# A change to a kernel

A Trainium2 kernel in raw Bass. Each change is traced through the code before it is run; then its result is given, and at the end why.

## The inputs

From the reference program:

~~~python
D_MODEL = 1024
BATCH = 1
SEQ = 256
DEPTH = 2
CHUNK = 64
HEAD_DIM = 64
D_POOL = D_MODEL // 4
POOL_WINDOWS = (2, 4, 8, 16)
N_POOL_GROUPS = len(POOL_WINDOWS)
POOL_GROUP = D_POOL // N_POOL_GROUPS
D_CHUNK = 3 * D_MODEL // 8
N_CHUNK_HEADS = D_CHUNK // HEAD_DIM
LEFT_CHUNKS = 8
BAND = (LEFT_CHUNKS + 1) * CHUNK
REL_CLIP = 128
D_SB = D_MODEL - D_POOL - D_CHUNK
N_SB_HEADS = D_SB // HEAD_DIM
SB_BLOCK = 128
D_IN = D_POOL + 3 * D_CHUNK + 3 * D_SB
D_FF = ((8 * D_MODEL // 3 + 127) // 128) * 128
N_EXPERTS = 8
TOP_K = 2
D_FF_EXPERT = D_FF
N_DENSE = (DEPTH + 1) // 2
N_MOE = DEPTH // 2
ALPHA = (2.0 * DEPTH) ** 0.25
BETA = (8.0 * DEPTH) ** -0.25
LN_EPS = 1e-5
RMS_EPS = 1e-6
NEG_INF = -1e30
GRID_W = 64
BLOCK = 128
NA_HEADS = 8
NA_ROW_K = 8
NA_COL_K = 16
SW_Q_HEADS = 8
SW_KV_HEADS = 2
SW_WINDOW = 128
DIFF_HEADS = 4
N_BRANCH = 3
BRANCH_W = 512
D_FF_2 = 2816
ROPE_THETA = 10000.0
EPS = 1e-6
NEG = -1e30
A_W = NA_HEADS * HEAD_DIM
B_QW = SW_Q_HEADS * HEAD_DIM
def setup_inputs(seed=0):
    out = dict(first_inputs(seed))
    for name, value in second_inputs(seed + 1).items():
        if name != "x":
            out[name + "_2"] = value
    return out
def setup_inputs(seed=0):
    import zlib
    import numpy as np
    out = dict(_drawn_inputs(seed))
    spreads = {}
    factors = {'pool_scale': 3.155, 'sw_sink_2': 8.0, 'diff_lambda_k1_2': 4.998, 'ffn2_post_g_2': 2.706}
    for name, (base, spread) in spreads.items():
        noise = np.random.default_rng([zlib.crc32(name.encode()), seed]).standard_normal(out[name].shape)
        drawn = base * np.exp(spread * noise) if base else spread * noise
        out[name] = __import__('jax').numpy.asarray(drawn.astype(out[name].dtype))
    for name, factor in factors.items():
        out[name] = (out[name] * factor).astype(out[name].dtype)
    return out
~~~

## The kernel

This version passes the check below. Parts that the changes do not touch are left out, as marked.

~~~python
import math
from contextlib import ExitStack
import numpy as np
import concourse.bass as bass
from concourse import mybir
F32 = mybir.dt.float32
F32R = mybir.dt.float32r
I32 = mybir.dt.int32
BF16 = mybir.dt.bfloat16
ALU = mybir.AluOpType
ACT = mybir.ActivationFunctionType
AX_X = mybir.AxisListType.X
P = 128
D = 1024
S = 256
TT = S // P
# ... lines 17 to 31 left out
D_IN = 2560
# ... lines 33 to 76 left out
    earlier = np.broadcast_to(np.tril(np.ones((8, 8)), -1).reshape(1, 64), (P, 64))
    return {"c_slots": slots.astype(np.float32), "c_masks": masks, "c_rope": rope, "c_pool": pool.astype(np.float32),
            "c_ident": np.eye(P, dtype=np.float32), "c_earlier": np.ascontiguousarray(earlier, dtype=np.float32)}
class Chunk:
    def __init__(self, half, rest):
        self.half, self.rest = half, rest
    def at(self, base):
        return self.half * 2 + (self.rest + base)
    def turns(self, first):
        return self.half + (self.rest // 2 + first)
    def next(self, n=1):
        return Chunk(self.half, self.rest + n)
# ... lines 89 to 94 left out
def program(nc, a, out):
    with ExitStack() as ctx:
        def sb(name, shape, dt=F32):
            return ctx.enter_context(nc.sbuf_tensor(name, shape, dt))
        def sem(name):
            return ctx.enter_context(nc.semaphore(name))
# ... lines 101 to 108 left out
        raw_a = sb("raw_a", [P, 2, 4096])
        hi_a = sb("hi_a", [P, 2, 4096], F32R)
        lo_a = sb("lo_a", [P, 2, 4096], F32R)
# ... lines 112 to 122 left out
        merged = sb("merged", [P, TT, D])
        vec = sb("vec", [P, 2, D])
# ... lines 125 to 129 left out
        ident = sb("ident", [P, P])
        rope = sb("rope", [P, 2, TT, HD])
        pre_g = sb("pre_g", [P, 3 * N_LAYERS * KD])
        stat = sb("stat", [P, 256])
        earlier = sb("earlier", [P, 64])
# ... lines 135 to 142 left out
        ss = stat[:, 0:8]
        rstd = stat[:, 8:16]
# ... lines 145 to 158 left out
        lam_e = stat[:, 126:128]
        nlam = stat[:, 128:129]
        nsink = stat[:, 136:144]
        zcol = stat[:, 144:145]
        chosen = stat[:, 160:176].rearrange("p (t e) -> p t e", t=TT)
        slot_of = stat[:, 176:192].rearrange("p (t e) -> p t e", t=TT)
        most = stat[:, 192:193]
# ... lines 166 to 177 left out
        acc = ctx.enter_context(nc.psum_tensor("acc", [P, 4, 512], F32))
        pp = ctx.enter_context(nc.psum_tensor("pp", [P, TT, 512], F32))
        tp = ctx.enter_context(nc.psum_tensor("tp", [P, 2, 512], F32))
        ext1 = nc.dram_tensor("chunk_bias_rows", [12, 511], F32, kind="Internal").ap()
        na_bias = nc.dram_tensor("na_bias", [NA_HEADS, S, S], F32, kind="Internal").ap()
# ... lines 183 to 189 stand in the diff
        s_ahalf = sem("s_ahalf")
        s_alo = sem("s_alo")
        s_aused = sem("s_aused")
        s_bhi = sem("s_bhi")
# ... lines 194 to 197 left out
        s_ppv = sem("s_ppv")
        s_acc = [sem("s_acc0"), sem("s_acc1")]
# ... lines 200 to 205 left out
        s_rows = sem("s_rows")
# ... lines 207 to 209 left out
        s_ss = sem("s_ss")
# ... lines 211 to 214 left out
        s_dve = sem("s_dve")
# ... lines 216 to 287 left out
        def ffn_walk(eng, experts, a_side, b_side, head, tail):
# ... lines 289 to 315 left out
            tail(Chunk(final_half, 2 * N_FCH - 1), Expert(experts - 1, 1), N_FCH - 1)
# ... lines 317 to 325 left out
        def worked(pieces):
# ... lines 327 to 329 left out
        def halves_in(kind, it):
            before, between, behind, items = HALVES[kind]
            return before + between + behind if it is None else sum(items[it])
        def is_first(e):
            return isinstance(e.index, int) and e.index == 0
        def is_last(e):
            return isinstance(e.index, int) and e.index == N_EXPERTS - 1
        def both(a_side, b_side, c, ea, ja, eb, jb):
            a_side(c.next(), ea, ja)
            b_side(c, eb, jb)
# ... lines 340 to 347 stand in the diff
                if n["a"] >= 2:
                    sp.wait_ge(s_alo, n["a"] - 1)
                for j in range(2):
                    cs = slice(j * w // 2, (j + 1) * w // 2)
                    sp.dma_start(raw_a[:, slot, cs], src[:, cs]).then_inc(s_al[slot], 16)
                n["a"] += 1
            def gate_up(weights, slot, e, j):
                for g in range(2):
                    sp.dma_start(raw_a[:, slot, g * 2048:(g + 1) * 2048],
                                 weights[0][bass.ds(e * P, P), bass.ds(j * 4096 + g * 2048, 2048)]) \
                      .then_inc(s_al[slot], 16)
            def first(weights, j):
                sp.wait_ge(s_alo, n["a"] - 1)
                gate_up(weights, n["a"] % 2, 0, j)
                n["a"] += 1
            def ffn(weights, experts, earlier, ahead=None):
                a0, b0, bu0 = n["a"] - 2, n["b"] - 1, n["bu"]
                if earlier:
                    sp.wait_ge(s_acc[1], earlier)
                def side_a(c, e, j):
                    sp.wait_ge(s_alo, c.at(a0 + 1))
                    gate_up(weights, (a0 + c.rest) % 2, e, j)
                def side_b(c, e, j):
                    slot = (b0 + c.rest) % 2
                    sp.wait_ge(s_bused, c.at(bu0 - 1))
                    sp.dma_start(raw_b[:, slot, :], weights[1][bass.ds(e * P, P), bass.ds(j * 2048, 2048)]) \
                      .then_inc(s_bl[slot], 16)
                def expert(e, half, odd, last):
# ... lines 376 to 379 left out
                    side_a(Chunk(half + 4, odd), e, N_FCH - 1)
                    side_b(Chunk(half + 4, odd), e, N_FCH - 3)
                    if last:
                        n["a"] = a0 + experts * N_FCH
                    for r in range(2):
                        c = Chunk(half + 4, odd + 1 + r)
                        if not last:
                            side_a(c, e + 1, r)
                        elif ahead:
                            ahead(r)
                        side_b(c, e, N_FCH - 2 + r)
                if experts == 1:
                    expert(0, 0, 0, True)
                else:
                    with sp.Fori(0, experts // 2 - 1) as ep:
                        expert(ep * 2, ep * N_FCH, 0, False)
                        expert(ep * 2 + 1, ep * N_FCH + 5, 1, False)
                    expert(experts - 2, (experts // 2 - 1) * N_FCH, 0, False)
                    expert(experts - 1, (experts // 2 - 1) * N_FCH + 5, 1, True)
                n["b"] += experts * N_FCH
                n["bu"] += experts * N_FCH - 1
            dense = (a["ffn_gu"][0], a["ffn_wd"][0])
            moe = (a["moe_gu"], a["moe_wd"])
# ... lines 403 to 409 stand in the diff
                first((dense, moe)[i], 0)
                first((dense, moe)[i], 1)
                if i == 0:
                    ffn(dense, 1, 0, lambda j: weight(wide(a["w_in"][1], 512 * j)))
                else:
                    ffn(moe, N_EXPERTS, 2, lambda j: first(ffn1[0], j))
            for l in range(N_LAYERS):
# ... lines 417 to 428 left out
                sp.wait_ge(s_mixed, 2 * (l + 1))
                ffn(ffn2[l], 1, 5 + 3 * l, (lambda j: first(ffn1[l + 1], j)) if l + 1 < N_LAYERS else None)
            for tt in range(TT):
                sp.wait_ge(s_x, TT * 3 * N_LAYERS + tt + 1)
                sp.dma_start(out[0, tt * P:(tt + 1) * P, :], x[:, tt, :]).then_inc(s_out, 16)
            sp.wait_ge(s_out, 32)
        @block.tensor
        def _(pe):
# ... lines 437 to 453 left out
            def turn_tile(tt, src, rows_at, g_at, lo_at):
                pe.wait_ge(s_rows, rows_at)
# ... lines 456 to 459 left out
            def transpose_rows(src, both_now=False):
                turn_tile(0, src, n["rows"] + 1, n["g"], n["lo"])
                pending.append((1, src, n["rows"] + 2, n["g"] + 2, n["lo"] + 2))
                n["rows"] += 2
                n["g"] += 4
                n["lo"] += 4
                n["uT"] = n["lo"]
                if both_now:
                    second_tile()
                pe.wait_ge(s_tlo, n["uT"] - 2)
# ... lines 470 to 477 left out
            def take_a():
                n["a"] += 1
                pe.wait_ge(s_alo, n["a"])
                return (n["a"] - 1) % 2
            def wait_pp():
                if n["ppa"]:
                    pe.wait_ge(s_ppa, n["ppa"])
                if n["ppv"]:
                    pe.wait_ge(s_ppv, n["ppv"])
            def project_out(kt, width, left_hi, left_lo, chunks):
                pe.wait_ge(s_accfree, n["acc"]) if n["acc"] else None
                for j in range(chunks):
# ... lines 490 to 492 left out
                    for tt in range(TT):
# ... lines 494 to 502 left out
                        if j + 1 == chunks:
                            mm.then_inc(s_acc[tt], 1)
# ... lines 505 to 508 left out
            def gather(e, count):
                pe.wait_ge(s_pick, count)
                one_hot, bank = pick(e.odd), 2 * e.odd
                for tt in range(TT):
                    ts = slice(tt * P, (tt + 1) * P)
                    nc.tensor.transpose(pp[:, 1, ts], one_hot[:, ts].bitcast(F32), ident[:, :])
                for k in range(KD):
                    ks = slice(k * P, (k + 1) * P)
                    for tt in range(TT):
                        for part, src in enumerate((x_hi, x_lo)):
                            mm = nc.tensor.matmul(acc[:, bank + k // 4, (k % 4) * P:(k % 4 + 1) * P],
# ... lines 520 to 523 left out
            def scatter(tt, bank, odd):
                lhs = put(odd)[:, tt * P:(tt + 1) * P]
                for h in range(2):
                    cs = slice(512 * h, 512 * (h + 1))
                    for part, src in enumerate((y_hi, y_lo)):
                        mm = nc.tensor.matmul(acc[:, bank + h, :], lhs, src[:, cs], start=(part == 0),
                                              stop=(part == 1), skip_group_check=True)
                return mm
            def ffn(experts, sparse=False):
                a0, b0, g0, lo0, ppv0 = n["a"], n["b"], n["g"], n["lo"], n["ppv"]
                tiles = 1 if sparse else TT
# ... lines 535 to 549 stand in the diff
                            if k == 4:
                                second_tile()
                            ts = slice(tile * P, (tile + 1) * P)
                            mm = split3(pp[:, tt, :], uT_hi[:, k, ts], uT_lo[:, k, ts], wh[:, :, k, :],
                                        wl[:, :, k, :], k == 0, k == KD - 1)
                        mm.then_inc(s_pp, TT // tiles)
                def turn(c):
                    bank = (g0 + c.rest) % 2
                    pe.wait_ge(s_ppv, c.half * 4 + (2 * c.rest + 2 + ppv0))
                    pe.wait_ge(s_tlo, c.at(lo0 - 1))
                    for kk in range(2):
                        for tt in range(tiles):
                            at = (kk * tiles + tt) * P
                            mm = nc.tensor.transpose(tp[:, bank, at:at + P],
                                                     rows[:, tt, FCH + kk * P:FCH + (kk + 1) * P], ident[:, :])
                    mm.then_inc(s_tps, 1)
# ... lines 566 to 568 left out
                def part(c, kk, tt, e, j):
                    slot = (b0 - 1 + c.rest) % 2
                    first = isinstance(j, int) and j == 0 and kk == 0 and (sparse or is_first(e))
                    last = isinstance(j, int) and j == N_FCH - 1 and kk == 1 and (sparse or experts == 1 or is_last(e))
# ... lines 573 to 576 left out
                    for h in range(2):
                        cs = slice(kk * 1024 + h * 512, kk * 1024 + (h + 1) * 512)
                        mm = split3(acc[:, bank + h, :], hT_hi[:, k, ts], hT_lo[:, k, ts], hb[:, cs],
# ... lines 580 to 586 left out
                    return mm
                def head():
                    if sparse:
                        pe.wait_ge(s_xlo, 1)
# ... lines 591 to 597 stand in the diff
                    if experts == 1 and isinstance(j, int) and j == N_FCH - 2:
                        enter(c)
                        part(c, 0, 0, e, j)
                        turn(c.next())
# ... lines 602 to 605 left out
                    turn(c.next())
                    if not sparse or not isinstance(j, int):
# ... lines 608 to 617 left out
                def tail(c, e, j):
                    if sparse:
                        down(c, e, j).then_inc(s_ylast, 1)
                        pe.wait_ge(s_ylo, experts)
                        pe.wait_ge(s_merged, 2 * experts - 1)
                        scatter(0, 2, e.odd).then_inc(s_acc[0], 1)
                        scatter(1, 0, e.odd).then_inc(s_acc[1], 1)
# ... lines 625 to 627 left out
                    part(c, 1, 0, e, j).then_inc(s_acc[0], 1)
                    if experts == 1:
                        part(Chunk(c.half, c.rest - 1), 1, 1, e, j - 1).then_inc(s_bused, 1)
                    part(c, 0, 1, e, j)
                    part(c, 1, 1, e, j).then_inc(s_acc[1], 1)
# ... lines 633 to 730 left out
            def mixer():
# ... lines 732 to 764 left out
                def turn(src, c0, tt):
                    n["lo"] += 1
                    group([(kk * P, src[:, tt, c0 + kk * P:c0 + (kk + 1) * P]) for kk in range(4)],
                          (s_tlo, n["lo"]), 0)
                    n["g"] += 1
                    n["hT"] = n["lo"]
                def mix(kind, src, before):
# ... lines 772 to 775 left out
                    def item(it, part):
                        if part == 0:
                            if before and it < TT:
                                turn(*before, it)
# ... lines 780 to 789 left out
                pe.wait_ge(s_accfree, n["acc"])
# ... lines 791 to 796 left out
                    piece()
                for tt in range(TT):
                    n["rows"] += 1
                    pe.wait_ge(s_rows, n["rows"])
# ... lines 801 to 815 stand in the diff
                        wait_tile(tt)
                        wh = hi_a[:, slot[0], :].rearrange("p (k n) -> p k n", k=KD)
                        wl = lo_a[:, slot[0], :].rearrange("p (k n) -> p k n", k=KD)
                        ts = slice(tt * P, (tt + 1) * P)
# ... lines 820 to 828 left out
                def out_piece():
                    tt, h = n["out"] // 2, n["out"] % 2
                    if n["out"] == 0:
                        slot[0] = take_a()
# ... lines 833 to 835 left out
                    wh = hi_a[:, slot[0], :].rearrange("p (k n) -> p k n", k=4)
                    wl = lo_a[:, slot[0], :].rearrange("p (k n) -> p k n", k=4)
# ... lines 838 to 844 left out
                def out_rest():
# ... lines 846 to 848 left out
                    for tt in range(TT):
# ... lines 850 to 856 left out
                        mm.then_inc(s_acc[tt], 1)
                    n["acc"] += 1
                def turn(tt, k0, bank):
                    n["rows"] += 1
                    n["lo"] += 1
                    n["g"] += 1
                    turned[tt, k0] = n["lo"]
                    pe.wait_ge(s_rows, n["rows"])
                    src = [t[:, tt, (k0 + kk) * P:(k0 + kk + 1) * P] for kk in range(4)]
                    if bank is not None:
                        group([(kk * P, src[kk]) for kk in range(4)], (s_tlo, n["lo"]), bank)
                        return
                    pe.wait_ge(*fill_free[0])
                    for kk in range(4):
                        mm = nc.tensor.transpose(pp[:, 0, kk * P:(kk + 1) * P], src[kk], ident[:, :])
                    mm.then_inc(s_tps, 1)
                    fill_free[0] = (s_tlo, n["lo"])
# ... lines 874 to 916 left out
                pe.wait_ge(s_accfree, n["acc"]) if n["acc"] else None
# ... lines 918 to 952 left out
            def moe():
                pe.wait_ge(s_crowd, 1)
                full = pe.value_load(crowded[0:1, 0:1], min_val=0, max_val=1)
                start = Tally(n)
                with pe.If(full > 0):
                    ffn(N_EXPERTS)
                n.clear()
# ... lines 960 to 970 stand in the diff
                    moe()
                else:
                    ffn(1)
            for l in range(N_LAYERS):
# ... lines 975 to 978 left out
                transpose_rows(merged)
                project_out(KD, 512, uT_hi, uT_lo, 2)
                transpose_rows(x)
                ffn(1)
# ... lines 983 to 989 stand in the diff
                slot = n["a"] % 2
                landed[slot] += 32
                act.wait_ge(s_al[slot], landed[slot])
                if freed:
                    act.wait_ge(*freed)
                nc.scalar.activation(hi_a[:, slot, :], raw_a[:, slot, :], ACT.Copy).then_inc(s_ahi, 1)
                n["a"] += 1
            def hi_tile(tt, gained=False):
                for g in range(2):
                    n["g"] += 1
                    if gained:
                        n["gained"] += 1
                        act.wait_ge(s_gained, n["gained"])
                        src = pT[:, g, :, :].rearrange("p k s -> p (k s)")
                    else:
                        act.wait_ge(s_tps, n["g"])
                        src = tp[:, (n["g"] - 1) % 2, :]
                    nc.scalar.activation(uT_hi[:, 4 * g:4 * g + 4, tt * P:(tt + 1) * P],
                                         src.rearrange("p (k s) -> p k s", k=4), ACT.Copy).then_inc(s_thi, 1)
            def hi_turned(tt):
                n["g"] += 1
                act.wait_ge(s_tps, n["g"])
                nc.scalar.activation(hT_hi[:, :, tt * P:(tt + 1) * P], tp[:, 0, :].rearrange("p (k s) -> p k s", k=4),
                                     ACT.Copy).then_inc(s_thi, 1)
            def hi_halves(size=4096):
                slot = n["a"] % 2
                landed[slot] += 32
                act.wait_ge(s_al[slot], landed[slot])
                for part in range(2):
                    cs = slice(part * size // 2, (part + 1) * size // 2)
                    nc.scalar.activation(hi_a[:, slot, cs], raw_a[:, slot, cs], ACT.Copy) \
                      .then_inc((s_ahalf, s_ahi)[part], 1)
                n["a"] += 1
# ... lines 1023 to 1058 left out
            def split_y(odd):
                nc.scalar.activation(y_hi[:, :].rearrange("p (h c) -> p h c", h=2), acc[:, 2 * odd:2 * odd + 2, :],
                                     ACT.Copy).then_inc(s_yhi, 1)
            def ffn(experts, final=False, sparse=False, scaled=False):
# ... lines 1063 to 1066 left out
                def hi_next(c, part):
# ... lines 1068 to 1070 left out
                    if part == 0:
                        act.wait_ge(s_al[slot], c.turns(0) * 32 + (base[slot] + 32))
                    cs = slice(part * 2048, (part + 1) * 2048)
                    nc.scalar.activation(hi_a[:, slot, cs], raw_a[:, slot, cs], ACT.Copy) \
                      .then_inc((s_ahalf, s_ahi)[part], 1)
                def silu(c):
                    for tt in range(tiles):
                        act.wait_ge(s_pp, c.half * 4 + (2 * c.rest + tt + 1 + TT - tiles + pp0))
# ... lines 1079 to 1081 left out
                def down_side(c):
# ... lines 1083 to 1085 left out
                    nc.scalar.activation(hT_hi[:, ks, :].rearrange("p k s -> p (k s)"),
                                         tp[:, (g0 + c.rest) % 2, 0:tiles * S], ACT.Copy).then_inc(s_thi, 1)
                    act.wait_ge(s_bl[slot], c.turns(0) * 16 + (base_b[slot] + 16))
                    act.wait_ge(s_bused, c.at(bu0 if sparse else bu0 - 1))
                    nc.scalar.activation((hi_c if slot and not sparse else hi_b)[:, :], raw_b[:, slot, :],
                                         ACT.Copy).then_inc(s_bhi, 1)
                def head():
                    if sparse:
                        nc.scalar.activation(x_hi[:, :, :], x[:, :, :], ACT.Copy).then_inc(s_xhi, 1)
# ... lines 1095 to 1127 left out
            def squares(srcs, unused=None):
                for src, col, b, scale in srcs:
# ... lines 1130 to 1138 left out
                    if n["ss"]:
                        act.wait_ge(s_ss, n["ss"])
                    nc.scalar.activation(scratch, src, ACT.Square, bias=b, scale=scale, accum_out=ss[:, col:col + 1]) \
                      .then_inc(s_ss, 1)
# ... lines 1143 to 1162 left out
            def attend(kind, between, behind, item, late=False):
# ... lines 1164 to 1167 left out
                def pair():
                    n["g"] += 1
                    act.wait_ge(s_tps, n["g"])
                    nc.scalar.activation(qkT[:, n["qkT"] % 2, :], tp[:, 0, :], ACT.Copy).then_inc(s_qkT, 1)
# ... lines 1172 to 1182 left out
                def copy_pT(it):
# ... lines 1184 to 1187 left out
                    nc.scalar.activation(pT[:, I % 2, :, :].rearrange("p k s -> p (k s)"), acc[:, 2 + I % 2, :],
                                         ACT.Copy).then_inc(s_pte, 1)
# ... lines 1190 to 1219 left out
            def first_mixer(i):
# ... lines 1221 to 1235 left out
                def turned(tt, k0, src):
                    n["g"] += 1
                    act.wait_ge(s_tps, n["g"])
                    nc.scalar.activation(uT_hi[:, k0:k0 + 4, tt * P:(tt + 1) * P],
                                         src.rearrange("p (k s) -> p k s", k=4), ACT.Copy).then_inc(s_thi, 1)
# ... lines 1241 to 1243 left out
                def chunk_item(it, part):
# ... lines 1245 to 1247 left out
                    if it == 5 and part == 0:
                        act.wait_ge(s_pla, i + 1)
                        nc.scalar.activation(sums, pp[0:64, :, :], ACT.Copy).then_inc(s_plb, 1)
# ... lines 1251 to 1273 left out
                hi_halves()
# ... lines 1275 to 1281 left out
                n["x"] += 1
                act.wait_ge(s_x, n["x"])
                squares([(x[:, tt, :], 2 + tt, 0.0, D ** -0.5)])
            def out_squares(tt, factor):
# ... lines 1286 to 1297 stand in the diff
                first_mixer(i)
                n["acc"] += 1
                for tt in range(TT):
                    norm_squares(tt)
                    hi_tile(tt)
                n["acc"] -= 1
                out_chunk(True)
                n["acc"] += 1
                if i == 1:
                    act.wait_ge(s_rnt, 1)
                    nc.scalar.activation(logit[:, :, :], logit[:, :, :], ACT.Exp).then_inc(s_rex, 1)
# ... lines 1309 to 1311 left out
                    start, landed_start, landed_b_start = Tally(n), list(landed), list(landed_b)
# ... lines 1313 to 1316 left out
                    landed[:] = landed_start
# ... lines 1318 to 1329 left out
            for l in range(N_LAYERS):
# ... lines 1331 to 1347 left out
                nc.scalar.activation(lam_e[:, :], lam_s[:, :], ACT.Exp).then_inc(s_lame, 1)
# ... lines 1349 to 1369 left out
        def _(dve):
            n = Tally()
            def link(ins):
                n["dve"] += 1
                ins.then_inc(s_dve, 1)
                dve.wait_ge(s_dve, n["dve"])
            def signal(s):
                dve.sem_inc(s, 1)
            def lo_chunk_a():
                slot = n["a"] % 2
                n["a"] += 1
                dve.wait_ge(s_ahi, n["a"])
                nc.vector.tensor_tensor(lo_a[:, slot, :], raw_a[:, slot, :], hi_a[:, slot, :].bitcast(F32),
                                        ALU.subtract).then_inc(s_alo, 1)
# ... lines 1384 to 1392 left out
            def lo_tile(tt, gained=False):
                for g in range(2):
                    n["thi"] += 1
                    if not gained:
                        n["g"] += 1
                    dve.wait_ge(s_thi, n["thi"])
                    ks, ts = slice(4 * g, 4 * g + 4), slice(tt * P, (tt + 1) * P)
                    src = pT[:, g, :, :].rearrange("p k s -> p (k s)") if gained else tp[:, (n["g"] - 1) % 2, :]
                    nc.vector.tensor_tensor(uT_lo[:, ks, ts], src.rearrange("p (k s) -> p k s", k=4),
                                            uT_hi[:, ks, ts].bitcast(F32), ALU.subtract).then_inc(s_tlo, 1)
            def lo_turned(tt):
# ... lines 1404 to 1407 left out
                nc.vector.tensor_tensor(hT_lo[:, :, ts], tp[:, 0, :].rearrange("p (k s) -> p k s", k=4),
                                        hT_hi[:, :, ts].bitcast(F32), ALU.subtract).then_inc(s_tlo, 1)
            def lo_halves(size=4096):
                slot = n["a"] % 2
                n["a"] += 1
                n["half"] += 1
                for part in range(2):
                    dve.wait_ge(*((s_ahalf, n["half"]), (s_ahi, n["a"]))[part])
                    cs = slice(part * size // 2, (part + 1) * size // 2)
                    ins = nc.vector.tensor_tensor(lo_a[:, slot, cs], raw_a[:, slot, cs],
                                                  hi_a[:, slot, cs].bitcast(F32), ALU.subtract)
                    if part:
                        ins.then_inc(s_alo, 1)
            def gain():
                slot = n["vec"] % 2
                dve.wait_ge(s_vec[slot], 16 * (n["vec"] // 2 + 1))
                n["vec"] += 1
                return slot
            def wait_rstd():
                n["rstd"] += 1
                dve.wait_ge(s_rstd, n["rstd"])
# ... lines 1429 to 1443 left out
            def split_y(odd, count):
                dve.wait_ge(s_yhi, count)
                nc.vector.tensor_tensor(y_lo[:, :].rearrange("p (h c) -> p h c", h=2), acc[:, 2 * odd:2 * odd + 2, :],
                                        y_hi[:, :].rearrange("p (h c) -> p h c", h=2).bitcast(F32),
                                        ALU.subtract).then_inc(s_ylo, 1)
            def merge(tt, bank, e):
                dve.wait_ge(s_merged, e * 2 + 1)
                o = merged[:, tt, :].rearrange("p (h c) -> p h c", h=2)
                nc.vector.scalar_tensor_tensor(out=o, in0=acc[:, bank:bank + 2, :],
                                               scalar=gates[:, tt, bass.ds(e, 1)], in1=o, op0=ALU.mult,
                                               op1=ALU.add).then_inc(s_merged, 1)
            def ffn(experts, final=False, sparse=False, scaled=False):
                a1, b0, g0, hi0, ppa0, half0 = n["a"], n["b"], n["g"], n["thi"], n["ppa"], n["half"]
                tiles = 1 if sparse else TT
                def lo_next(c, part):
# ... lines 1459 to 1461 left out
                    dve.wait_ge((s_ahalf, s_ahi)[part], c.at((half0, a1)[part] + 1))
# ... lines 1463 to 1465 left out
                    if part:
                        ins.then_inc(s_alo, 1)
                def hidden(c, e):
                    for tt in range(tiles):
                        dve.wait_ge(s_ppa, c.half * 4 + (2 * c.rest + tt + 1 + TT - tiles + ppa0))
# ... lines 1471 to 1480 left out
                        ins.then_inc(s_ppv, TT // tiles)
                def turned(c):
# ... lines 1483 to 1485 left out
                    nc.vector.tensor_tensor(hT_lo[:, ks, :].rearrange("p k s -> p (k s)"),
                                            tp[:, (g0 + c.rest) % 2, 0:tiles * S],
                                            hT_hi[:, ks, :].rearrange("p k s -> p (k s)").bitcast(F32),
                                            ALU.subtract).then_inc(s_tlo, 1)
                def lo_b_rows(c):
# ... lines 1491 to 1493 left out
                    nc.vector.tensor_tensor(lo_b[:, slot, :], raw_b[:, slot, :], hb[:, :].bitcast(F32),
                                            ALU.subtract).then_inc(s_blo, 1)
                def head():
                    if sparse:
                        nc.vector.memset(merged[:, :, :], 0.0).then_inc(s_merged, 1)
# ... lines 1499 to 1510 left out
                def body(c, e, j):
# ... lines 1512 to 1523 left out
                    if sparse and isinstance(j, int):
# ... lines 1525 to 1530 left out
                        if j == 4 and is_last(e):
                            dve.wait_ge(s_merged, 2 * experts - 1)
# ... lines 1533 to 1535 left out
                def tail(c, e, j):
                    if sparse:
                        split_y(e.odd, experts)
                        dve.wait_ge(s_merged, 2 * experts)
# ... lines 1540 to 1548 left out
            def norm_front(tt, g, sparse=False, factor=ALPHA):
                dve.wait_ge(s_acc[tt], n["acc"])
                bank = 2 - 2 * tt if sparse else 2 * tt
                o, y = x[:, tt, :].rearrange("p (h c) -> p h c", h=2), acc[:, bank:bank + 2, :]
                if sparse:
                    link(nc.vector.scalar_tensor_tensor(out=o, in0=y, scalar=gates[:, tt, N_EXPERTS - 1:N_EXPERTS],
                                                        in1=o, op0=ALU.mult, op1=ALU.add, accum_out=sm[:, tt:tt + 1]))
                else:
                    link(nc.vector.scalar_tensor_tensor(out=o, in0=o, scalar=factor, in1=y, op0=ALU.mult, op1=ALU.add,
                                                        accum_out=sm[:, tt:tt + 1]))
                nc.vector.tensor_scalar(nmean[:, tt:tt + 1], sm[:, tt:tt + 1], -1.0 / D * D ** -0.5, None, ALU.mult) \
                  .then_inc(s_nmean, 1)
                link(nc.vector.tensor_scalar(nmean[:, 2 + tt:3 + tt], sm[:, tt:tt + 1], -1.0 / D, None, ALU.mult))
                link(nc.vector.scalar_tensor_tensor(out=centred(tt), in0=x[:, tt, :], scalar=nmean[:, 2 + tt:3 + tt],
                                                    in1=vec[:, g, :], op0=ALU.add, op1=ALU.mult))
            def norm_back(tt, b):
                wait_rstd()
                link(nc.vector.scalar_tensor_tensor(out=x[:, tt, :], in0=centred(tt), scalar=rstd[:, 6 + tt:7 + tt],
                                                    in1=vec[:, b, :], op0=ALU.mult, op1=ALU.add))
                signal(s_rows)
            def layer_norm(sparse=False, which=None, factor=ALPHA):
                n["acc"] += 1
                gained = which is not None
                g, b = gain(), gain()
                norm_front(0, g, sparse, factor)
                norm_back(0, b)
                if gained:
                    signal(s_x)
                norm_front(1, g, sparse, factor)
                signal(s_accfree)
                if gained:
                    gained_tile(which)
                lo_tile(0, gained)
                norm_back(1, b)
                signal(s_vecused)
                signal(s_vecused)
                if gained:
# ... lines 1586 to 1607 stand in the diff
                gained_tile(which)
                lo_tile(1, True)
            def attend(kind, dst, ahead, item):
                maps = MAPS[kind]
                items = maps // 2 if kind == "diff" else maps
# ... lines 1613 to 1615 left out
                def scores(m):
# ... lines 1617 to 1621 left out
                    s_in, s_o_ = acc[:, M % 2, :].rearrange("p (t k) -> p t k", t=TT), sc[:, M % 2, :, :]
                    if biased:
                        n["bias"] += 1
                        dve.wait_ge(s_bias, n["bias"])
                        add = bias[:, (n["bias"] - 1) % 2, :, ::-1]
                    else:
                        add = mask[:, :, :]
                    if kind == "diff":
                        ins = nc.vector.tensor_scalar(s_o_, s_in, SCALE, None, ALU.mult)
# ... lines 1631 to 1731 left out
            def first_mixer(i):
# ... lines 1733 to 1751 left out
                def turned(tt, k0, src):
# ... lines 1753 to 1756 left out
                    nc.vector.tensor_tensor(uT_lo[:, ks, ts], src.rearrange("p (k s) -> p k s", k=4),
                                            uT_hi[:, ks, ts].bitcast(F32), ALU.subtract).then_inc(s_tlo, 1)
# ... lines 1759 to 1762 left out
                def out_piece():
# ... lines 1764 to 1769 left out
                    nc.vector.scalar_tensor_tensor(out=x[:, tt, cs], in0=x[:, tt, cs], scalar=ALPHA, in1=pp[:, h, :],
                                                   op0=ALU.mult, op1=ALU.add).then_inc(s_fev, 1)
# ... lines 1772 to 1851 left out
            def mix_pieces(count, at_once=False):
                for _ in range(count):
# ... lines 1854 to 1857 left out
                    if what == "in":
# ... lines 1859 to 1861 left out
                        else:
                            dve.wait_ge(s_fill, n["fill"])
                            n["fev"] += 1
                            nc.vector.tensor_scalar(dst[:, 1, c0:c0 + width], pp[:, 1, 0:width], pre_rstd[:, 1:2],
                                                    None, ALU.mult).then_inc(s_fev, 1)
                            n["fea_at%d" % m], n["fev_at%d" % m] = n["fea"], n["fev"]
                    elif what == "gate":
# ... lines 1869 to 1873 left out
                        nc.vector.scalar_tensor_tensor(out=rows[:, p, gate_at(m):gate_at(m) + 512], in0=pp[:, p, :],
                                                       scalar=pre_rstd[:, p:p + 1],
                                                       in1=vec[:, n["bgate"], 512 * j:512 * (j + 1)], op0=ALU.mult,
                                                       op1=ALU.add).then_inc(s_fev, 1)
                        if p == 1:
                            dve.wait_ge(s_fev, n["fev"])
                            signal(s_gl)
                            if j == 1:
                                signal(s_vecused)
                    else:
# ... lines 1884 to 1891 left out
                        nc.vector.tensor_tensor((merged if br == 0 else t)[:, tt, cs], gate, pp[:, p % 2, :], ALU.mult) \
                          .then_inc(s_fev, 1)
                        if br:
                            dve.wait_ge(s_fev, n["fev"])
                            link(nc.vector.tensor_tensor(merged[:, tt, cs], merged[:, tt, cs], t[:, tt, cs], ALU.add))
                        if br == 2 and h == 1:
                            signal(s_rows)
                    if at_once and last_piece(m, p):
                        mix_late()
            nc.vector.memset(stat[:, :], 0.0).then_inc(s_zero, 1)
# ... lines 1902 to 1918 stand in the diff
                    dve.wait_ge(s_const, 32)
                    dve.wait_ge(s_preg, 16)
                    dve.wait_ge(s_ext, 64)
                first_mixer(i)
                layer_norm(factor=1.0)
                lo_chunk_a()
                if i == 1:
                    n["pp"] += 2
                    dve.wait_ge(s_pp, n["pp"])
                    for tt in range(TT):
                        link(nc.vector.tensor_copy(logit[:, tt, :], pp[:, tt, 0:8]))
                    for tt in range(TT):
# ... lines 1931 to 1936 left out
                        link(nc.vector.tensor_tensor(cmp2[:, :], cmp2[:, :], earlier[:, :], ALU.mult))
                        link(nc.vector.tensor_tensor(cmp1[:, :], cmp1[:, :], cmp2[:, :], ALU.add))
                        link(nc.vector.tensor_reduce(rank, c1v, AX_X, ALU.add))
                        link(nc.vector.tensor_scalar(chosen[:, tt, :], rank, 2.0, None, ALU.is_lt))
                        link(nc.vector.tensor_reduce(top[:, tt:tt + 1], logit[:, tt, :], AX_X, ALU.max))
                        link(nc.vector.tensor_scalar(logit[:, tt, :], logit[:, tt, :], top[:, tt:tt + 1], None,
                                                     ALU.subtract))
                    signal(s_chosen)
                    signal(s_rnt)
                    dve.wait_ge(s_rex, 1)
                    for tt in range(TT):
                        link(nc.vector.tensor_tensor(gates[:, tt, :], chosen[:, tt, :], logit[:, tt, :], ALU.mult))
# ... lines 1949 to 1975 left out
            for l in range(N_LAYERS):
# ... lines 1977 to 2006 left out
                signal(s_sum)
# ... lines 2008 to 2011 left out
                for tt in range(TT):
                    v = mixb[:, tt, 1280:1792].rearrange("p (h d) -> p h d", h=4)
                    link(nc.vector.tensor_tensor(v, v, rstd[:, 4 * tt:4 * tt + 4].unsqueeze(2)
                                                 .to_broadcast([P, 4, 128]), ALU.mult))
                    link(nc.vector.tensor_tensor(v, v, vec[:, slot, 0:128].unsqueeze(1)
                                                 .to_broadcast([P, 4, 128]), ALU.mult))
                    signal(s_rows)
                mix_pieces(2, True)
                signal(s_vecused)
# ... lines 2021 to 2023 left out
                for tt in range(TT):
                    lo_tile(tt)
                lo_halves()
                lo_chunk_a()
                across(3 * l + 2)
                lo_chunk_a()
# ... lines 2030 to 2038 stand in the diff
            def link(ins):
                n["pool"] += 1
                ins.then_inc(s_pool, 1)
                g.wait_ge(s_pool, n["pool"])
            def load_gain():
                k = n["vec"]
                if k < len(GAINS):
# ... lines 2046 to 2049 left out
                    g.dma_start(vec[:, k % 2, 0:w], row_bcast(src)).then_inc(s_vec[k % 2], 16)
                    n["vec"] += 1
            def root(count, c0, c1, eps, signalled):
                n["ss"] += count
                if count:
                    g.wait_ge(s_ss, n["ss"])
                dst = pre_rstd if signalled is s_pre else rstd[:, c0:c1]
                link(nc.gpsimd.tensor_scalar(ss[:, c0:c1], ss[:, c0:c1], eps, None, ALU.add))
                nc.gpsimd.tensor_tensor(dst, ss[:, c0:c1], half_pow[:, c0:c1], ALU.pow).then_inc(signalled, 1)
            def load_mask(which):
                if n["maskused"]:
                    g.wait_ge(s_maskused, n["maskused"])
                g.dma_start(mask[:, :, :], a["c_masks"][which].rearrange("(t p) k -> p t k", p=P)).then_inc(s_mask, 16)
                n["mask"] += 1
            def biases(load, heads, masked=True):
# ... lines 2065 to 2071 left out
                for h in range(heads):
# ... lines 2073 to 2076 left out
                    g.wait_ge(s_biasl[k % 2], n["landed%d" % (k % 2)])
# ... lines 2078 to 2088 left out
            def post_norm(factor):
                for tt in range(TT):
                    root(1, tt, tt + 1, RMS_EPS / factor ** 2, s_rstd)
                load_gain()
# ... lines 2093 to 2237 left out
~~~

## The check

Each version is built for the chip and then run in the instruction-level simulator with its race detector on. The run must end, and the outputs must be finite and agree with the reference within bounds. A version can fail by a data race, a semaphore race, a deadlock, NaN or inf, wrong values, a read of memory that it has not written, or a refusal by the build. The simulator fills memory that was never written with NaN and refuses most reads of bytes that still belong to an earlier tile.

## Change 1, to the kernel above

~~~diff
--- before.py
+++ after.py
@@ -183,7 +183,9 @@
         ext2 = nc.dram_tensor("na_bias_rows", [112, 127], F32, kind="Internal").ap()
         s_const = sem("s_const")
         s_zero = sem("s_zero")
-        s_xin = sem("s_xin")
+        s_xin = [sem("s_xin0"), sem("s_xin1")]
+        s_early = sem("s_early")
+        s_earlylo = sem("s_earlylo")
         s_al = [sem("s_al0"), sem("s_al1")]
         s_bl = [sem("s_bl0"), sem("s_bl1")]
         s_ahi = sem("s_ahi")
@@ -340,8 +342,12 @@
         @block.sync
         def _(sp):
             n = Tally()
-            sp.dma_start(ident[:, :], a["c_ident"]).then_inc(s_xin, 16)
-            sp.dma_start(x[:, :, :], a["x"][0].rearrange("(t p) d -> p t d", p=P)).then_inc(s_xin, 16)
+            sp.dma_start(ident[:, :], a["c_ident"]).then_inc(s_xin[0], 16)
+            sp.dma_start(x[:, 0, :], a["x"][0, 0:P, :]).then_inc(s_xin[0], 16)
+            sp.dma_start(raw_a[:, 0, 0:2048], a["w_in"][0][:, 0:2048]).then_inc(s_early, 16)
+            sp.dma_start(x[:, 1, :], a["x"][0, P:2 * P, :]).then_inc(s_xin[1], 16)
+            sp.dma_start(raw_a[:, 0, 2048:4096], a["w_in"][0][:, 2048:4096]).then_inc(s_al[0], 16)
+            n["a"] = 1
             n["b"], n["bu"] = 1, 2
             def weight(src):
                 slot, w = n["a"] % 2, src.shape[1]
@@ -403,7 +409,7 @@
             ffn1 = [(a["ffn1_w_gu_2"][l], a["ffn1_w_down_2"][l]) for l in range(N_LAYERS)]
             ffn2 = [(a["ffn2_w_gu_2"][l], a["ffn2_w_down_2"][l]) for l in range(N_LAYERS)]
             for i in range(N_LAYERS):
-                for j in range(2 if i else 0, D_IN // 512):
+                for j in range(2 if i else 1, D_IN // 512):
                     weight(wide(a["w_in"][i], 512 * j))
                 for j in range(2):
                     weight(a["w_out"][i][:, 4096 * j:4096 * (j + 1)])
@@ -535,15 +541,18 @@
                 def gate_up(c, e, j):
                     slot = (a0 + c.rest) % 2
                     pe.wait_ge(s_alo, c.at(a0 + 1))
+                    opening = experts == 1 and isinstance(j, int) and j == 1
                     if c.rest == 0:
                         wait_pp()
                     else:
-                        pe.wait_ge(s_ppv, c.half * 4 + (2 * c.rest + ppv0))
+                        pe.wait_ge(s_ppv, c.half * 4 + (2 * c.rest - opening + ppv0))
                     if sparse and isinstance(j, int) and j == 0:
                         pe.wait_ge(s_glo, e.index + 1)
                     wh = hi_a[:, slot, :].rearrange("p (g k n) -> p g k n", g=2, k=KD)
                     wl = lo_a[:, slot, :].rearrange("p (g k n) -> p g k n", g=2, k=KD)
                     for tt in range(tiles):
+                        if opening and tt == 1:
+                            turn(Chunk(c.half, c.rest - 1))
                         wait_tile(tt)
                         tile = e.odd if sparse else tt
                         for k in range(KD):
@@ -591,7 +600,8 @@
                         pe.wait_ge(s_accfree, n["acc"])
                         gather(Expert(0, 0), 1)
                     gate_up(Chunk(0, 0), Expert(0, 0), 0)
-                    turn(Chunk(0, 0))
+                    if experts > 1:
+                        turn(Chunk(0, 0))
                 def side_b(c, e, j):
                     if not sparse and isinstance(j, int) and j == 0 and is_first(e):
                         pe.wait_ge(s_accfree, n["acc"])
@@ -801,15 +811,20 @@
                     turn(mixb, OUT_AT["diff"], tt)
                 for _ in range(4):
                     piece()
-            def first_mixer():
+            def first_mixer(i):
                 n["worked"] = n["out"] = 0
                 fill_free[:] = pp_free
                 turned = {}
                 def halves(count):
                     for _ in range(count):
                         tt, part = n["worked"] // 2 % 2, n["worked"] % 2
-                        if n["worked"] % 4 == 0:
+                        if n["worked"] % 4 == 0 and (i or n["worked"]):
                             slot[0] = take_a()
+                        elif i == 0 and n["worked"] == 0:
+                            pe.wait_ge(s_earlylo, 1)
+                            slot[0] = 0
+                        elif i == 0 and n["worked"] == 1:
+                            take_a()
                         n["worked"] += 1
                         if part == 0 and fill_free[tt] is not None:
                             pe.wait_ge(*fill_free[tt])
@@ -960,11 +975,11 @@
                 n.update(start)
                 with pe.If(full < 1):
                     ffn(N_EXPERTS, sparse=True)
-            pe.wait_ge(s_xin, 32)
+            pe.wait_ge(s_xin[0], 32)
             pe.sem_inc(s_bused, 2)
             for i in range(N_LAYERS):
-                transpose_rows(x, i == 0)
-                first_mixer()
+                transpose_rows(x)
+                first_mixer(i)
                 transpose_rows(x)
                 if i == 1:
                     router()
@@ -983,7 +998,7 @@
         @block.scalar
         def _(act):
             n = Tally()
-            landed = [0, 0]
+            landed = [-16, 0]
             n["b"], n["bu"] = 1, 2
             landed_b = [0, 0]
             def hi_chunk_a(freed=None):
@@ -1286,12 +1301,18 @@
                 act.wait_ge(s_acc[tt], n["acc"])
                 squares([(acc[:, 2 * tt:2 * tt + 2, :], tt, 0.0, D ** -0.5 / factor)])
             act.wait_ge(s_zero, 2)
-            for tt in range(TT):
-                hi_tile(tt)
+            nc.scalar.activation(stat[:, 146:147], zcol, ACT.Exp)
+            hi_tile(0)
+            act.wait_ge(s_early, 16)
+            nc.scalar.activation(hi_a[:, 0, 0:2048], raw_a[:, 0, 0:2048], ACT.Copy).then_inc(s_ahalf, 1)
+            landed[0] += 32
+            n["a"] += 1
+            act.wait_ge(s_al[0], landed[0])
+            nc.scalar.activation(hi_a[:, 0, 2048:4096], raw_a[:, 0, 2048:4096], ACT.Copy).then_inc(s_ahi, 1)
+            hi_tile(1)
             for i in range(N_LAYERS):
                 if i == 0:
-                    hi_chunk_a()
-                    hi_chunk_a()
+                    hi_halves()
                     act.wait_ge(s_rt, 16)
                     nc.scalar.activation(rt_hi[:, :], rt[:, :], ACT.Copy).then_inc(s_rhi, 1)
                     act.wait_ge(s_ext, 64)
@@ -1586,22 +1607,26 @@
                     signal(s_x)
                     gained_tile(which)
                 lo_tile(1, gained)
-            def post_norm(tt, slot):
+            def post_front(tt, slot):
+                dve.wait_ge(s_acc[tt], n["acc"])
+                link(nc.vector.tensor_tensor(merged[:, tt, :].rearrange("p (h c) -> p h c", h=2),
+                                             acc[:, 2 * tt:2 * tt + 2, :],
+                                             vec[:, slot, :].rearrange("p (h c) -> p h c", h=2), ALU.mult))
+            def post_back(tt):
                 wait_rstd()
-                o = merged[:, tt, :]
-                link(nc.vector.scalar_tensor_tensor(out=o.rearrange("p (h c) -> p h c", h=2),
-                                                    in0=acc[:, 2 * tt:2 * tt + 2, :], scalar=rstd[:, tt:tt + 1],
-                                                    in1=vec[:, slot, :].rearrange("p (h c) -> p h c", h=2),
-                                                    op0=ALU.mult, op1=ALU.mult))
-                link(nc.vector.tensor_tensor(x[:, tt, :], x[:, tt, :], o, ALU.add))
+                link(nc.vector.scalar_tensor_tensor(out=x[:, tt, :], in0=merged[:, tt, :], scalar=rstd[:, tt:tt + 1],
+                                                    in1=x[:, tt, :], op0=ALU.mult, op1=ALU.add))
                 signal(s_x)
             def across(which):
+                n["acc"] += 1
                 slot = gain()
-                post_norm(0, slot)
+                post_front(0, slot)
+                post_back(0)
                 signal(s_rows)
+                post_front(1, slot)
                 gained_tile(which)
                 lo_tile(0, True)
-                post_norm(1, slot)
+                post_back(1)
                 signal(s_rows)
                 signal(s_accfree)
                 signal(s_vecused)
@@ -1902,17 +1927,24 @@
             dve.wait_ge(s_zero, 1)
             nc.vector.memset(half_pow, -0.5).then_inc(s_zero, 1)
             dve.wait_ge(s_zero, 2)
-            dve.wait_ge(s_xin, 32)
-            signal(s_rows)
+            dve.wait_ge(s_xin[0], 32)
             signal(s_rows)
             signal(s_blo)
-            for tt in range(TT):
-                lo_tile(tt)
+            lo_tile(0)
+            n["a"], n["half"] = 1, 1
+            dve.wait_ge(s_ahalf, 1)
+            nc.vector.tensor_tensor(lo_a[:, 0, 0:2048], raw_a[:, 0, 0:2048], hi_a[:, 0, 0:2048].bitcast(F32),
+                                    ALU.subtract).then_inc(s_earlylo, 1)
+            dve.wait_ge(s_xin[1], 16)
+            signal(s_rows)
+            dve.wait_ge(s_ahi, 1)
+            nc.vector.tensor_tensor(lo_a[:, 0, 2048:4096], raw_a[:, 0, 2048:4096], hi_a[:, 0, 2048:4096].bitcast(F32),
+                                    ALU.subtract).then_inc(s_alo, 1)
+            lo_tile(1)
             for i in range(N_LAYERS):
                 n["layer"] = i
                 if i == 0:
-                    lo_chunk_a()
-                    lo_chunk_a()
+                    lo_halves()
                     dve.wait_ge(s_rhi, 1)
                     nc.vector.tensor_tensor(rt_lo[:, :], rt[:, :], rt_hi[:, :].bitcast(F32), ALU.subtract) \
                       .then_inc(s_rlo, 1)
@@ -2030,9 +2062,11 @@
                 ffn(1, l + 1 == N_LAYERS, scaled=True)
                 if l + 1 < N_LAYERS:
                     across(3 * (l + 1))
+            n["acc"] += 1
             slot = gain()
             for tt in range(TT):
-                post_norm(tt, slot)
+                post_front(tt, slot)
+                post_back(tt)
         @block.gpsimd
         def _(g):
             n = Tally()
~~~

### Trace

1. The hunks in order.
- Semaphores: `s_xin` becomes a pair; `s_early`, `s_earlylo` are new.
- SP opening: `x` loads per tile, chunk 0 of `w_in[0]` goes to `raw_a` slot 0 in two halves (`s_early`, `s_al[0]`), `n["a"] = 1`.
- SP layer loop: layer 0 starts at `j = 1`.
- PE `gate_up`: `opening` lowers the `s_ppv` wait by 1 and moves `turn` of chunk 0 inside chunk 1; touches `pp`, `tp`, `rows`.
- PE `head`: `turn(Chunk(0, 0))` only for `experts > 1`.
- PE `first_mixer(i)`: first half waits `s_earlylo`, second half calls `take_a`.
- PE start: waits `s_xin[0]`; `both_now` dropped.
- ACT: `landed = [-16, 0]`; an Exp into `stat[:, 146:147]`; split copies to `hi_a` slot 0; `hi_halves()` for chunk 1.
- DVE: `post_norm` splits into `post_front` (reads `acc`, writes `merged`) and `post_back`; `n["acc"] += 1` in `across` and at the end.
- DVE opening: split `lo_a` slot 0, `lo_halves()` for chunk 1.

2. Input DMAs. `s_xin[0]` takes two DMAs, and PE and DVE both wait for the full 32. `s_xin[1]` and `s_early` take one DMA each and are waited at 16. DVE signals the second `s_rows` only after `dve.wait_ge(s_xin[1], 16)`, and `turn_tile` for tile 1 waits `n["rows"] + 2`, so `x[:, 1, :]` has landed. Is `a["w_in"][0][:, 0:2048]` the same data as `wide(a["w_in"][0], 0)`? `wide` is left out; the slice to 4096 exceeds `D_IN = 2560`, so it is legal only for a pre-tiled input, as `w_out` is sliced by 4096.

3. `s_al[0]` counts. Chunk 0 now adds 16. ACT: `landed[0] = -16 + 32 = 16`, and the wait is 16. Chunk 2 in slot 0 is issued after `sp.wait_ge(s_alo, n["a"] - 1)` with `n["a"] = 2`, that is `s_alo >= 1`, which follows the ACT copy behind the wait for 16. It brings the count to 48, and `landed[0]` becomes 48. Chunk 1 goes to slot 1 without a wait, `landed[1] = 32`. The totals agree.

4. `s_ahalf`, `s_ahi`, `s_alo`. ACT increments `s_ahalf` to 1 and `s_ahi` to 1 for chunk 0, then `hi_halves` makes both 2. DVE sets `n["a"], n["half"] = 1, 1`, and `lo_halves` waits `(s_ahalf, 2)` and `(s_ahi, 2)`. `s_alo` is 1 after chunk 0 and 2 after chunk 1. `half0` is taken from `n["half"]`, so later waits shift with the two added increments. PE: `worked == 0` waits `s_earlylo` and reads k 0 to 3 of slot 0 if part 0 covers columns 0:2048 (the k range is left out); `worked == 1` waits `s_alo >= 1`; `worked == 4` takes slot 1 at `s_alo >= 2`.

5. Can the opening deadlock? ACT runs `hi_tile(0)`, two weight copies, `hi_tile(1)`, which waits `s_tps` 3 and 4. PE issues the deferred tile 1 from `wait_tile` or `second_tile`, after `s_earlylo` and possibly `s_alo >= 1`. DVE posts both before `lo_tile(1)`, and the ACT copies that both need stand before `hi_tile(1)`. No cycle forms. The Exp reads `zcol` and writes column 146 behind `act.wait_ge(s_zero, 2)`; no printed view names column 146.

6. The moved `turn`, with `experts == 1`, `c = Chunk(0, 1)`, `j = 1`. The wait becomes `s_ppv >= ppv0 + 1`: `hidden` has finished tile 0 of chunk 0, so `pp[:, 0, :]` is free. Before `tt == 1`, `turn(Chunk(0, 0))` waits `s_ppv >= ppv0 + 2`, which frees `pp[:, 1, :]` and both `rows` tiles. `both` runs `a_side` before `b_side`, so the turn still precedes the down matmuls. Does `hidden` of chunk 1, tile 0, overwrite `rows[:, 0, FCH:]` before the turn reads it? Tile 0's `mm.then_inc(s_pp, ...)` now fires before the turn is issued, so `s_pp` no longer covers it. Any other wait in `silu` or `hidden` stands in lines left out, and this is not settled here. For `experts > 1`, `opening` is False and nothing moves.

7. `post_front` and the `acc` banks. The old `post_norm` began with `wait_rstd()` and only then read `acc[:, 2 * tt:2 * tt + 2, :]`. The chain behind `s_rstd`: ACT `out_squares` waits `act.wait_ge(s_acc[tt], n["acc"])`, reads the same `acc[:, 2 * tt:2 * tt + 2, :]` in `squares` and increments `s_ss`; GpSimd `root` waits `s_ss` and increments `s_rstd`. So the DVE read came after the ACT read was complete.

8. After the change, `post_front(0, slot)` waits `dve.wait_ge(s_acc[0], n["acc"])` and reads banks 0 and 1 at once; `wait_rstd()` has moved to `post_back`, after the read. ACT is released by the same increment, for example `part(c, 1, 0, e, j).then_inc(s_acc[0], 1)`, and reads banks 0 and 1 on all 128 partitions. Does anything order the two reads? `gain()` waits on a DMA semaphore, `link` on `s_dve`, and neither involves ACT. For tile 1, `post_front(1, slot)` follows `post_back(0)`, whose `s_rstd` covers only the squares of tile 0; ACT's read of banks 2 and 3 starts on `s_acc[1]`, as does DVE's. Both pairs are unordered.

9. Is a read beside a read harmless? The Trainium skill, in "PSUM — Partial Sum Buffer", states that ScalarE and VectorE on the same bank and quadrant at once raise `PSUM_COLLISION`, reads against reads included, and that colliding readers mostly get wrong data. The pair in step 8 is such a bank conflict. It first arises at the first `across`, and again in the closing loop.

10. The count in `post_front`. DVE's `n["acc"]` is raised in `layer_norm` and now in each `across`, once per `s_acc` round if every other round has its own count; the calls in lines 1977 to 2006 and 2021 to 2023 are left out. `s_accfree` is still signalled after `post_back(1)`, behind the linked read of tile 1, so PE cannot overwrite `acc` early.

11. `merged` is now written earlier, and `post_front(1, slot)` stands before `gained_tile`. PE's `transpose_rows(merged)` reads precede the `project_out` matmuls that increment `s_acc`, and matmuls complete in program order, so that write is covered. The arithmetic is `(acc * g) * rstd + x`, the same product up to rounding. Operands: one PSUM input in `post_front`, all SBUF in `post_back`.

12. Weighing. The opening counts close in steps 2 to 5. The `rows` question of step 6 depends on unseen lines and would also be a data race. The unordered ACT and DVE reads of `acc` banks 0 and 1 follow from the printed lines on every schedule, since the only ordering wait was moved behind the read. The forecast is a data race in the form of a PSUM bank conflict at the first `post_front`.

Verdict before the run: it fails with a data race (chance of passing: 30 in 100).

### Result

The version failed with a data race.

~~~text
PsumBankConflict: PSUM bank conflict (core 0): Activation READ(acc) and the earlier DVE READ(acc) both use PSUM bank 0, partitions 0-31, and nothing orders them: the earlier instruction is DVE instruction #899 and engine Activation is only synchronized with DVE instructions through #896.
Prior Instruction I-18084 : DVE TensorTensor wait:S[s_acc0]>=5 out=[dt.float32@merged_set:[[2048, 128], [1, 1024]]] in=[dt.float32@acc_set:[[2048, 128], [1, 1024]], dt.float32@vec_set:[[2048, 128], [1, 1024]]] op=AluOpType.mult  update:S[s_dve]++1
Current Instruction I-14756 : ACT Activation wait:S[s_ss]>=22 out=[dt.float32@sc_set:[[1024, 128], [1, 1024]], dt.float32@stat_set:[[256, 128], [1, 1]]] in=[dt.float32@acc_set:[[2048, 128], [1, 1024]], 0, 0.0625, 0] func=ActivationFunctionType.Square  update:S[s_ss]++1
~~~

## Trying a fix

Step 8 found this: DVE's `post_front` multiply, #899 behind `s_acc0` >= 5, and ACT's Square both read bank 0 unordered. DVE needs the completion of each square. GpSimd already waits for it before `root`, so a relay in `post_norm` covers both tiles and the closing loop.

~~~diff
--- before.py
+++ after.py
@@ -187,4 +187,5 @@
         s_early = sem("s_early")
         s_earlylo = sem("s_earlylo")
+        s_squared = sem("s_squared")
         s_al = [sem("s_al0"), sem("s_al1")]
         s_bl = [sem("s_bl0"), sem("s_bl1")]
@@ -1610,4 +1611,6 @@
             def post_front(tt, slot):
                 dve.wait_ge(s_acc[tt], n["acc"])
+                n["squared"] += 1
+                dve.wait_ge(s_squared, n["squared"])
                 link(nc.vector.tensor_tensor(merged[:, tt, :].rearrange("p (h c) -> p h c", h=2),
                                              acc[:, 2 * tt:2 * tt + 2, :],
@@ -2123,4 +2126,6 @@
             def post_norm(factor):
                 for tt in range(TT):
+                    g.wait_ge(s_ss, n["ss"] + 1)
+                    g.sem_inc(s_squared, 1)
                     root(1, tt, tt + 1, RMS_EPS / factor ** 2, s_rstd)
                 load_gain()
~~~

Each `post_front` now starts after the matching Square has completed, while its multiply still needs no `rstd`. The two relays come from consecutive `root` turns, so the counts match. A deadlock would need ACT to place `hi_tile(0, True)` before `out_squares(1)`, in left-out lines; `root`'s order makes that unlikely. The earlier write of `merged` tile 1 and the `n["acc"]` counts of later rounds remain smaller risks. Chance of passing: 80 in 100.

The patched version deadlocked.

~~~text
DeadlockException: Deadlock detected!
simulate(): machine quiescent with 8 timeline(s) still parked — deadlock:
  Core 0: DVE waits for PL, PL waits for ACT, ACT waits for DVE.
  The program has branches, so an instruction said to be still to come may never run.
  Core 0: DVE is stuck at I-18094 (TensorTensor, kernel.py:1615): s_squared (Sem106) is 1 and must be >= 2. PL I-20152 (EventSemaphore, just before kernel.py:2094) would add 1, but PL is stuck at it; 10 more instructions would add to it.
  Core 0: PL is stuck at I-20152 (EventSemaphore, just before kernel.py:2094): s_ss (Sem133) is 23 and must be >= 24. ACT I-14763 (Activation, kernel.py:1157) would add 1, but comes 3 instructions after I-14758, where ACT is stuck; 20 more instructions would add to it.
[cut]
~~~

### A second try, on top of the first

The first bank conflict is gone and #899's round now passes tile 0; the first patch fell short on tile 1. DVE stands at `post_front(1, slot)` with `s_squared` 1 of 2, GpSimd's relay waits for `s_ss` 24 at 23, and ACT's next Square comes 3 instructions after one where ACT waits for DVE. That one is likely `hi_tile(0, True)` waiting for `s_gained`, which `gained_tile(which)` gives only after `post_front(1, slot)`. The change had hoisted that read above `gained_tile`, ahead of anything that can release ACT. A repair has to let DVE serve ACT first and read banks 2 and 3 afterwards. Right after `lo_tile(0, True)` is safe whatever the left-out lines hold: the old `post_norm(1, slot)` stood there and waited on `s_rstd`, which needs the same Square.

~~~diff
--- before.py
+++ after.py
@@ -1627,7 +1627,7 @@
                 post_back(0)
                 signal(s_rows)
-                post_front(1, slot)
                 gained_tile(which)
                 lo_tile(0, True)
+                post_front(1, slot)
                 post_back(1)
                 signal(s_rows)
~~~

At its new place the `s_squared` wait asks less than the `s_rstd` wait that stood there before the change, so it adds no cycle, and it still orders the read behind the Square. Tile 0 and the closing loop keep the change's split. What remains is a later fault that the deadlock hid: the `n["acc"]` counts of later rounds or the early write of `merged` tile 0. Neither shows an error in the printed lines. Chance of passing: 87 in 100.

The patched version passed the check.

The run confirms the cure in the simulator; the patched version was not run on a chip. It keeps the split and tile 0's early product, and gives up tile 1's place ahead of `gained_tile`. That was more than the fault asked. The deadlock message shows ACT waiting for DVE ahead of its Square for tile 1 while DVE stood at the tile 1 multiply, so the release comes from DVE after that multiply. In the first `across` the change therefore already had DVE's tile 1 read complete before the Square. The first try's "DVE needs the completion of each square" was false there, and so was the second try's claim that a repair has to let DVE serve ACT first: leaving out the `s_squared` wait for tile 1 in that `across` would keep the order DVE first (not run). The kept `s_acc` wait is redundant, since the Square waits for it. The first try's "`root`'s order makes that unlikely" was false: `root` counts squares, and `hi_tile` holds none. That ACT stood in `hi_tile(0, True)` is a guess at left-out lines.

## Why change 1 failed

The Trainium skill, in "PSUM — Partial Sum Buffer", gives the rule: two engines on one bank and quadrant at once collide, read against read included. Before the change `wait_rstd()` stood ahead of the `acc` read and protected it. On a chip an overlap raises `PSUM_COLLISION` and mostly returns wrong data (not run).

The first patch brought a second fault: a wait must not stand ahead of work that its own signal needs. The wait for tile 1's Square stood before `gained_tile(which)`, and ACT was waiting for DVE before that Square.

The trace in hindsight. Step 8 decided the verdict with its tile 0 pair, on the chain of step 7 and the rule of step 9; the message names that pair. Step 8 is false where it calls the tile 1 pair unordered in the first `across`: there ACT's Square for tile 1 stands behind a signal that DVE gives only after `post_front(1, slot)`, as the deadlock message shows. The wait on ACT's side stands in left-out lines, so the printed code did not settle that pair. The patched version reverses its order and puts the read behind the Square.

Steps 2, 4, 5, 6 and 10 rested partly on left-out lines. The patched version leaves the opening, the moved `turn` and the `n["acc"]` counts as they were and passes, so the slice of step 2, the k range of step 4, the `rows` doubt of step 6 and the counts of step 10 raise no fault in the simulator; the line that guards `rows` stays unseen. Step 11 notes that `post_front(1, slot)` stands before `gained_tile`. That was harmless for `merged`, but once the read had to wait for ACT, that place closed a cycle.

To carry over. When a change moves a PSUM read ahead of a wait, follow the chain behind that wait and check whether it ordered the read after another engine's access to the same bank. Two readers released by the same matmul semaphore get no order from it, so look on both engines for another wait that orders them; ScalarE and VectorE reads of one bank and quadrant collide. When an order is added, check whether the pair is already ordered the other way round, and that nothing the other engine needs first stands behind the new wait.
